# A change to a kernel

A Trainium2 kernel in Tile for eight cores. Each change is traced through the code before it is run; then its result is given, and at the end why.

## The inputs

From the reference program:

~~~python
D_MODEL = 1024
BATCH = 1
SEQ = 256
DEPTH = 2
N_HEADS = 16
HEAD_DIM = D_MODEL // N_HEADS
D_FF = 4 * D_MODEL
N_MIXERS = 2
N_A_LAYERS = (DEPTH + 1) // 2
N_B_LAYERS = DEPTH // 2
NUM_BUCKETS = 32
MAX_DISTANCE = 128
MOBA_BLOCK = 256
MOBA_TOPK = 3
MOBA_Q_CHUNK = 64
DSA_Q_LORA = 256
DSA_KV_LORA = 256
IDX_HEADS = 8
IDX_DIM = 64
DSA_TOPK_MAX = 256
DSA_Q_CHUNK = 128
DSA_IN_DIM = DSA_Q_LORA + DSA_KV_LORA + IDX_DIM + IDX_HEADS
EPS = 1e-6
NEG = -1e30
kernel_name = "hybrid_moba_dsa_decoder"
_drawn_inputs = setup_float32
def setup_float32(seed: int = 0) -> dict:
    key = jax.random.key(0)
    ks = jax.random.split(key, 20)
    D, H, Dh = D_MODEL, N_HEADS, HEAD_DIM
    nrm = lambda k, shape, s: jax.random.normal(k, shape, jnp.float32) * s
    gain = lambda k, shape: 1.0 + 0.05 * jax.random.normal(k, shape, jnp.float32)
    return {
        "x": nrm(ks[0], (BATCH, SEQ, D), 1.0),
        "rel_bias": nrm(ks[1], (NUM_BUCKETS, H), 0.2),
        "ln_attn": gain(ks[2], (DEPTH, D)),
        "ln_mlp": gain(ks[3], (DEPTH, D)),
        "moba_w_qkv": nrm(ks[4], (N_A_LAYERS, D, 3 * D), D ** -0.5),
        "moba_w_o": nrm(ks[5], (N_A_LAYERS, D, D), D ** -0.5),
        "dsa_w_in": nrm(ks[6], (N_B_LAYERS, D, DSA_IN_DIM), D ** -0.5),
        "dsa_g_q": gain(ks[7], (N_B_LAYERS, DSA_Q_LORA)),
        "dsa_g_kv": gain(ks[8], (N_B_LAYERS, DSA_KV_LORA)),
        "dsa_w_uq": nrm(ks[9], (N_B_LAYERS, DSA_Q_LORA, H * Dh), DSA_Q_LORA ** -0.5),
        "dsa_w_qi": nrm(ks[10], (N_B_LAYERS, DSA_Q_LORA, IDX_HEADS * IDX_DIM), DSA_Q_LORA ** -0.5),
        "dsa_w_uk": nrm(ks[11], (N_B_LAYERS, H, Dh, DSA_KV_LORA), DSA_KV_LORA ** -0.5),
        "dsa_w_uv": nrm(ks[12], (N_B_LAYERS, H, DSA_KV_LORA, Dh), DSA_KV_LORA ** -0.5),
        "dsa_w_o": nrm(ks[13], (N_B_LAYERS, H * Dh, D), (H * Dh) ** -0.5),
        "mlp_w_up": nrm(ks[14], (DEPTH, D, D_FF), D ** -0.5),
        "mlp_w_down": nrm(ks[15], (DEPTH, D_FF, D), 0.5 * D_FF ** -0.5),
        "final_norm": gain(ks[16], (D,)),
    }
def setup_float32(seed=0):
    import zlib
    import numpy as np
    out = dict(_drawn_inputs(seed))
    spreads = {}
    factors = {'dsa_g_kv': 3.604}
    for name, (base, spread) in spreads.items():
        noise = np.random.default_rng([zlib.crc32(name.encode()), seed]).standard_normal(out[name].shape)
        drawn = base * np.exp(spread * noise) if base else spread * noise
        out[name] = __import__('jax').numpy.asarray(drawn.astype(out[name].dtype))
    for name, factor in factors.items():
        out[name] = (out[name] * factor).astype(out[name].dtype)
    return out
def setup_inputs():
    return {k: jnp.asarray(v).astype(jnp.bfloat16) for k, v in setup_float32(0).items()}
~~~

## The kernel

This version passes the check below. Parts that the changes do not touch are left out, as marked.

~~~python
import math
import ml_dtypes
import numpy as np
import concourse.bass as bass
from concourse import mybir
BF = mybir.dt.bfloat16
F32 = mybir.dt.float32
A = mybir.AluOpType
AF = mybir.ActivationFunctionType
AX = mybir.AxisListType.X
ALL8 = ("core_a", "core_b", "hbm")
G = [list(range(8))]
NEG = -1e30
EPS = 1e-6
def input_shard_spec():
    return {
        "moba_w_o": (None, None, ALL8),
        "mlp_w_up": (None, None, ALL8),
        "mlp_w_down": (None, ALL8, None),
    }
def _consts():
    eye = np.eye(128, dtype=np.float32)
# ... lines 23 to 29 left out
    rep[:] = np.tile(np.eye(32, dtype=np.float32), (4, 4))
# ... lines 31 to 51 left out
def kernel(tc, ins, outs):
    nc = tc.nc
    E = mybir.EngineType
    with tc.manual_schedule(engines={E.PE, E.Activation, E.DVE}):
        _kernel(tc, nc, ins, outs[0])
def _kernel(tc, nc, ins, out):
# ... lines 58 to 63 left out
    tdram = nc.dram_tensor("bias_scratch", [16, 512], BF)
    mm = nc.tensor.matmul
    V, S, PL = nc.vector, nc.scalar, nc.gpsimd
    H2 = range(2)
    with tc.sbuf_pool(name="sb", bufs=1) as pool, tc.sbuf_pool(name="wk", bufs=2) as wk, \
            tc.psum_pool(name="ps", bufs=7) as pp:
        def ps(shape=(128, 512), dt=F32):
            return pp.tile(list(shape), dt, name="ps", tag="ps")
        def T(shape, dt, name, tag=None):
            return pool.tile(list(shape), dt, name=name, tag=tag or name)
        def W(shape, dt, name, bufs=2):
            return wk.tile(list(shape), dt, name=name, tag=name, bufs=bufs)
        def after(load, gate):
            tc.add_manual_dep(
                load.ins, gate.ins.name,
                mybir.DependencyInfo(mybir.DependencyClass.Sync, mybir.DependencyReason.DATA), reason="load order")
        def in_turn(later, earlier):
            tc.add_manual_dep(
                later.ins, earlier.ins.name,
                mybir.DependencyInfo(mybir.DependencyClass.NoSync, mybir.DependencyReason.DATA), reason="Pool order")
        def sync_load(o, i, gate=None):
            d_ = nc.sync.dma_start(out=o, in_=i)
            if gate is not None:
                after(d_, gate)
            return d_
# ... lines 89 to 105 left out
        def load_qkv(b, gate=None):
            sync_load(wqkv[b][:], ins["moba_w_qkv"][0][:, bass.ds(pid * 128 + b * 1024, 128)]
                      .rearrange("(k p) c -> p k c", p=128), gate)
# ... lines 109 to 114 left out
        pdum = pp.tile([128, 512], F32, name="pdum", tag="pdum", bufs=1)
        def keep_warm(n):
            for _ in range(n):
                mm(pdum[:], zb[:, 0:128], zb[:], start=True, stop=True)
        onesf = T([128, 128], F32, "onesf")
        V.memset(onesf[:], 1.0)
        mhalf = T([128, 2], F32, "mhalf")
        V.memset(mhalf[:], -0.5)
# ... lines 123 to 128 left out
        def rsqrt(dst, src):
            n, w = src.shape
            return PL.tensor_tensor(dst, src, mhalf[0:n, 0:w], op=A.pow)
        rs = T([128, 2], F32, "rs")
        ss = T([128, 4], F32, "ss")
# ... lines 134 to 136 left out
        def transpose_x(t, ks=range(8)):
            for k in ks:
                nc.tensor.transpose(xp[t][k % len(xp[t])][:, k // len(xp[t])], xt[t][:, k * 128:(k + 1) * 128], ident)
        def square_x(t):
            junk = W([128, 1024], BF, "junk", 1)
            S.activation(junk[:, 0:512], xt[t][:, 0:512], AF.Square, scale=1.0 / 32, accum_out=ss[:, t:t + 1])
            V.tensor_tensor_reduce(out=junk[:, 512:1024], in0=xt[t][:, 512:1024], in1=xt[t][:, 512:1024],
                                   scale=1.0 / 1024, scalar=EPS, op0=A.mult, op1=A.add, accum_out=ss[:, 2 + t:3 + t])
        def mean_x(t):
            PL.tensor_tensor(ss[:, 2 + t:3 + t], ss[:, 2 + t:3 + t], ss[:, t:t + 1], op=A.add)
            rsqrt(rs[:, t:t + 1], ss[:, 2 + t:3 + t])
        xT = [[(T([128, 128], BF, f"xh{t}{k}"), T([128, 128], BF, f"xl{t}{k}")) for k in range(8)] for t in H2]
        def split_hi(t, k):
            S.activation(xT[t][k][0][:], xp[t][k % len(xp[t])][:, k // len(xp[t])], AF.Copy, scale=gT[:, k:k + 1])
        def split_lo(t, k):
            V.scalar_tensor_tensor(xT[t][k][1][:], xp[t][k % len(xp[t])][:, k // len(xp[t])], gT[:, k:k + 1], xT[t][k][0][:],
                                   op0=A.mult, op1=A.subtract)
        QT, KT, Vv = [None] * 2, [None] * 2, [None] * 2
        rbc, rd = [None] * 2, [None] * 2
        def row_scale_v(t):
            rd[t] = W([128, 128], F32, "rd")
            V.tensor_scalar(rd[t][:], identf[:], rs[:, t:t + 1], None, op0=A.mult)
        prow = [None] * 2
        def row_scale_mm(t):
            mm(prow[t][:], onesf[:], rd[t][:], start=True, stop=True)
        def row_scale_copy(t):
            rbc[t] = T([128, 128], F32, f"rbc{t}")
            S.copy(rbc[t][:], prow[t][:])
        def project(b, t, p=None, ks=range(8)):
            p = p or ps([128, 128])
            for k in ks:
                for e in H2:
                    if b < 2:
                        mm(p[:], wqkv[b][:, k], xT[t][k][e][:], start=k + e == 0, stop=k + e == 8)
                    else:
                        mm(p[:], xT[t][k][e][:], wqkv[2][:, k], start=k + e == 0, stop=k + e == 8)
            return p
        def finish(b, t, p):
            v = T([128, 128], F32, f"qkv{b}{t}")
            if b == 0:
                V.scalar_tensor_tensor(v[:], p[:], 0.125, rbc[t][:], op0=A.mult, op1=A.mult)
                QT[t] = v
            elif b == 1:
                V.tensor_tensor(v[:], p[:], rbc[t][:], op=A.mult)
                KT[t] = v
            else:
                S.activation(v[:], p[:], AF.Copy, scale=rs[:, t:t + 1])
                Vv[t] = v
        strip = T([128, 2, 256], BF, "strip")
        def scores(t):
            nk = 128 * (t + 1)
            r = []
            for h in H2:
                hs = slice(h * 64, h * 64 + 64)
                p = ps([128, 256])
                for kt in range(t + 1):
                    mm(p[:, kt * 128:(kt + 1) * 128], QT[t][hs], KT[kt][hs], start=kt == 0, stop=False,
                       skip_group_check=True)
                r.append(p)
            for h in H2:
                last = mm(r[h][:, :nk], j128, strip[:, h, 256 - nk:256], start=False, stop=True, skip_group_check=True)
            return r, last
        nms = [T([128, 8], F32, f"nm{t}") for t in H2]
        Ps = [[T([128, 256], F32, f"P{t}{h}") for h in H2] for t in H2]
        PTs = [T([128, 2, 2, 128], F32, f"PT{t}", tag=f"pr{t}") for t in H2]
        def sm_max(t, h, pS):
            nk = 128 * (t + 1)
            V.reduce_max(nms[t][:, h:h + 1], pS[h][:, :nk], axis=AX, negate=True)
        def sm_exp(t, h, pS):
            nk = 128 * (t + 1)
            S.activation(Ps[t][h][:, :nk], pS[h][:, :nk], AF.Exp, bias=nms[t][:, h:h + 1],
                         accum_out=nms[t][:, 2 + h:3 + h])
        def sm_norm(t, h):
            nk = 128 * (t + 1)
            V.reciprocal(nms[t][:, 4 + h:5 + h], nms[t][:, 2 + h:3 + h])
            V.tensor_scalar(Ps[t][h][:, :nk], Ps[t][h][:, :nk], nms[t][:, 4 + h:5 + h], None, op0=A.mult)
        def transpose_p(t):
            for h in H2:
                p = ps([128, 2, 128])
                for kt in range(t + 1):
                    nc.tensor.transpose(p[:, kt], Ps[t][h][:, kt * 128:(kt + 1) * 128], identf[:])
                if h ^ t:
                    S.copy(PTs[t][:, h, :t + 1], p[:, :t + 1])
                else:
                    V.tensor_copy(PTs[t][:, h, :t + 1], p[:, :t + 1])
        oTa, olast = [], []
        def attend(t):
            po = ps([128, 128])
            for h in H2:
                hs = slice(h * 64, h * 64 + 64)
                for kt in range(t + 1):
                    mm(po[hs], Vv[kt][:, hs], PTs[t][:, h, kt], start=kt == 0, stop=kt == t)
            oT = T([128, 2, 128], BF, f"oT{t}")
            S.copy(oT[:, 0], po[:])
            olast.append(V.tensor_tensor(oT[:, 1], po[:], oT[:, 0], op=A.subtract))
            oa = T([128, 8, 2, 128], BF, f"oTa{t}")
# ... lines 233 to 253 left out
        tb2 = T([2, 384], BF, "tb2")
        tcopy = S.copy(tb2[:], ptb[:])
        row_scale_v(0)
        for h in H2:
            s_ = tb2[h:h + 1, 0:256].copy()
            s_ = bass.AP(tensor=s_.tensor, offset=s_.offset, ap=[list(s_.ap[0]), [1, 128], [1, 256]])
            nc.sync.dma_start(out=strip[:, h], in_=s_)
# ... lines 261 to 269 left out
        def load_up(l, gate):
            for k in range(4):
                sync_load(wup[l][:, 2 * k:2 * k + 2], ins["mlp_w_up"][l][256 * k:256 * (k + 1), :]
                          .rearrange("(k p) c -> p k c", p=128), gate)
        def load_down(l, gate, js=range(4)):
            for j in js:
                sync_load(wdn[l][:, j], ins["mlp_w_down"][l][128 * j:128 * (j + 1), :], gate)
# ... lines 277 to 293 left out
        pS, _ = scores(0)
# ... lines 295 to 337 left out
        def split_x(src, gcol, i, t):
            xs = T([128, 2, 128], BF, f"xs{i}{t}")
            S.activation(xs[:, 0], src, AF.Copy, scale=gcol)
            xlast[0] = V.scalar_tensor_tensor(xs[:, 1], src, gcol, xs[:, 0], op0=A.mult, op1=A.subtract)
            return xs
        def gather_x(xs, i, t):
            xa = T([128, 8, 2, 128], BF, f"xa{i}{t}")
            with tc.collective(replica_groups=G, shared_outs=[xa[:]], sems=1, stream=f"half{t}") as cc:
                inc = cc.remote_dma_broadcast_einops(xa[:], xs[:], remote_sem=cc.sems[0], repeat="R p e f -> S p R e f")
                cc.wait_inc(cc.sems[0], inc, acquire=[xa[:]])
            return xa
        def square_T(xT_):
            sq = W([128, 128], F32, "sq")
            S.activation(sq[:] if len(xT_.shape) == 2 else sq[:].rearrange("p (u f) -> p u f", u=2), xT_, AF.Square)
            return sq
        def sum_x(xT_, i, t, sq=None):
            sq = sq or square_T(xT_)
            p = ps([1, 128])
            mm(p[:], onesf[:, 0:1], sq[:], start=True, stop=True)
            s1 = T([1, 128], F32, f"s1{i}{t}")
            S.copy(s1[:], p[:])
            s8 = T([8, 128], F32, f"s8{i}{t}")
            with tc.collective(replica_groups=G, shared_outs=[s8[:]], sems=1, stream=f"sums{i}{t}") as cc:
# ... lines 361 to 366 left out
        def give_x(xT_, t):
            xw = T([128, 8, 16], F32, f"xw{t}")
            with tc.collective(replica_groups=G, shared_outs=[xw[:]], sems=1, stream=f"give{t}") as cc:
                inc = cc.remote_dma_broadcast_einops(xw[:], xT_.rearrange("p (s t) -> p s t", s=8),
                                                     remote_sem=cc.sems[0], rearrange="R p S t -> S p R t")
                in_turn(cc.last_trigger, sent[-1])
                sent.append(cc.last_trigger)
                cc.wait_inc(cc.sems[0], inc, acquire=[xw[:]])
            return xw
        x1a, s81 = [None] * 2, [None] * 2
        pa = [T([128, 2, 9, 64], F32, f"pa{t}") for t in H2]
        def out_proj(t):
            p = ps([128, 128])
            mm(p[:], xo[:, t], ident, start=True, stop=False)
            for k in range(8):
                for e in H2:
                    mm(p[:], wo1[:, k], oTa[t][:, k, e], start=False, stop=k + e == 8)
            xs = split_x(p[:], gown[:, 0:1], 0, t)
            V.tensor_copy(pa[t][:, :, 8], p[:].rearrange("p (u f) -> p u f", u=2))
            x1a[t] = gather_x(xs, 0, t)
        out_proj(0)
        load_down(0, xlast[0], (2, 3))
        pS, _ = scores(1)
# ... lines 390 to 400 left out
        def up0(t, j2, between=None):
# ... lines 402 to 415 left out
            r2 = W([128, 2, 128], F32, "r2")
            V.tensor_tensor(r2[:], r[:], r[:], op=A.mult)
            V.tensor_tensor(hh[:, js, 1], r2[:], hh[:, js, 0], op=A.subtract)
            return last
        def norm2_mm(t):
            p = ps([128, 128])
            mm(p[:], onesf[0:8, :], s81[t][:], start=True, stop=True)
            return p
        def norm2_fin(t, p):
            v = T([128, 128], F32, f"r2bc{t}")
            V.tensor_scalar(v[:], p[:], 1.0 / 1024, EPS, op0=A.mult, op1=A.add)
            V.reciprocal(v[:], v[:])
            r2bc.append(v)
# ... lines 429 to 431 left out
        def down0(t, js, pd):
            for n in range(4):
                for m2 in H2:
                    m = 2 * n + m2
                    for j in js:
                        for e in H2:
                            last = mm(pd[n][:, m2], wdn[0][:, j, m * 128:(m + 1) * 128], hT[t][:, j, e],
                                      start=m2 + j + e == 0, stop=j + e == 4, skip_group_check=True)
            return last
        def scale0(t, n, p):
            return V.tensor_tensor(
                prs[t][:, :, 2 * n:2 * n + 2].rearrange("p u m f -> p m u f"),
                p[:].rearrange("p m (u f) -> p m u f", u=2),
                r2bc[t][:].rearrange("p (u f) -> p u f", u=2).unsqueeze(1).broadcast_to((128, 2, 2, 64)),
                op=A.mult)
        sent = []
        def exchange0(t):
            q = pa[t]
            with tc.collective(replica_groups=G, shared_outs=[q[:, u, 0:8] for u in H2], sems=2,
                               stream=f"half{t}") as cc:
                incs = [cc.remote_dma_broadcast_einops(q[:, u, 0:8], prs[t][:, u], remote_sem=cc.sems[u],
                                                       rearrange="R p S f -> S p R f") for u in H2]
                sent.append(cc.last_trigger)
                for u in H2:
                    cc.wait_inc(cc.sems[u], incs[u], acquire=[q[:, u, 0:8]])
        x2T = [T([128, 128], F32, f"x2T{t}") for t in H2]
        def reduce2(t, u):
            V.tensor_reduce(x2T[t][:, 64 * u:64 * u + 64], pa[t][:, u].rearrange("p r f -> p f r"), axis=AX, op=A.add)
        gate1a = up0(0, 0, lambda: attend(1))
        x3p = T([128, 8, 2, 64], BF, "x3p")
        PL.memset(x3p[:], 0.0)
        s81[0] = sum_x(pa[0][:, :, 8], 0, 0, sq00)
        win = T([128, 8, 584], BF, "win")
        def load_win(ks, gate):
            for k in ks:
                sync_load(win[:, 2 * k:2 * k + 2], ins["dsa_w_in"][0][256 * k:256 * (k + 1), :]
                          .rearrange("(k p) c -> p k c", p=128), gate)
# ... lines 469 to 478 left out
        rsel = T([64, 2, 128], F32, "rsel")
        PL.memset(rsel[:], 0.0)
        wqi = T([128, 2, 512], BF, "wqi")
        sync_load(wqi[:], ins["dsa_w_qi"][0].rearrange("(k p) c -> p k c", p=128), gate1)
# ... lines 483 to 513 left out
        for half in H2:
            for g in range(4):
                s_ = tdram[4 * g:4 * g + 1, bass.ds(240 - 128 * half - pid * 16, 256)].copy()
                s_ = bass.AP(tensor=s_.tensor, offset=s_.offset, ap=[[512, 4], [1, 16], [1, 256]])
                in_turn(sync_load(b1[half * 64:(half + 1) * 64, g], s_, gate3), wuv_load)
        x2a, s82 = [None] * 2, [None] * 2
        for u in H2:
            reduce2(0, u)
        pn = norm2_mm(1)
        up0(1, 1)
        xs = split_x(x2T[0][:], gown[:, 1:2], 1, 0)
        x2a[0] = gather_x(xs, 1, 0)
        wo2 = T([128, 8, 1024], BF, "wo2")
        def load_wo2(ks, gate):
            for k in ks:
                sync_load(wo2[:, k], ins["dsa_w_o"][0][128 * k:128 * (k + 1), :], gate)
        sq0 = square_T(x2T[0][:])
        norm2_fin(1, pn)
        pd = [ps([128, 2, 128]) for _ in range(4)]
        down0(1, (0, 1), pd)
        down0(1, (2, 3), pd)
        for n in range(4):
            scale0(1, n, pd[n])
        exchange0(1)
        gkf = T([128, 2], F32, "gkf")
        gk8 = T([128, 2], F32, "gk8")
        wki = T([128, 8, 2, 64], BF, "wki", tag="wqkv2")
        V.tensor_copy(repf[:], rep[0:64])
        for t in H2:
            V.tensor_copy(rsel[32 * t:32 * t + 32, t], rep[32 * t:32 * t + 32])
        V.tensor_copy(gkf[:], gk[:])
        V.tensor_scalar(gk8[:], gk[:], -0.125, None, op0=A.mult)
        for a_ in H2:
            V.tensor_copy(wki[:, :, a_], win[:, :, 512:576])
        keep_warm(2)
        s82[0] = sum_x(x2T[0][:], 1, 0, sq0)
        keep_warm(1)
        ckv = [None] * 2
        ckvT = T([128, 2, 256], BF, "ckvT")
        def key_index(p, t, us):
            for k in range(8):
                for e in H2:
                    g_ = mm(p[:, us], wki[:, k].rearrange("p a d -> p (a d)"), x2h(t, us, k, e),
                            start=k + e == 0, stop=k + e == 8)
            return g_
        def x2h(t, us, k, e):
            return x2a[0][:, k, e] if t == 0 else x2a[1][:, us.start // 64, k, e]
        kiT = [T([128, 128], F32, f"kiT{t}") for t in H2]
        kn = T([128, 6], F32, "kn")
        kd = [T([128, 128], F32, f"kd{t}") for t in H2]
        rkbc = T([128, 256], F32, "rkbc")
        def key_norm(t, p):
            V.tensor_scalar(kn[:, t:t + 1], p[:], 1.0 / 1024, EPS, op0=A.mult, op1=A.add)
            rsqrt(kn[:, 2 + t:3 + t], kn[:, t:t + 1])
        def key_diag(t):
            V.tensor_scalar(kd[t][:], identf[:], kn[:, 2 + t:3 + t], None, op0=A.mult)
        def key_row(t):
            p = ps([128, 128])
            mm(p[:], onesf[:], kd[t][:], start=True, stop=True)
            S.copy(rkbc[:, t * 128:(t + 1) * 128], p[:])
        def key_eps():
            PL.tensor_scalar(kn[:, 4:6], kn[:, 0:2], EPS, None, op0=A.mult)
        def inv_norm(dst, msq, emx):
            first = PL.tensor_tensor(msq, msq, emx, op=A.add)
            rsqrt(dst, msq)
            return first
        def latent_mm(t):
            p = ps([128, 256])
            for k in range(8):
                if t == 0:
                    mm(p[:], x2a[0][:, k, 0], win[:, k, 256:512], start=k == 0, stop=k == 7)
            for u in range(2 * t):
                for k in range(8):
                    mm(p[64 * u:64 * u + 64], x2a[1][:, u, k, 0], win[:, k, 256:512], start=k == 0, stop=k == 7)
            return p
        def latent_sq(t, p):
            sq = W([128, 256], F32, "sqk", 1)
            a = T([128, 4], F32, f"sk{t}")
            S.activation(sq[:], p[:], AF.Square, scale=1.0 / 16, accum_out=a[:, 0:1])
            return a
        def latent_norm(t, a):
            inv_norm(a[:, 3:4], a[:, 0:1], kn[:, 4 + t:5 + t])
        def latent_fin(t, p, a):
            v = T([128, 256], BF, f"ckv{t}")
            S.activation(v[:], p[:], AF.Copy, scale=a[:, 3:4])
            ckv[t] = v
        def latent_t(t):
            p = ps([128, 2, 128], BF)
            for c in H2:
                nc.tensor.transpose(p[:, c], ckv[t][:, c::2], ident)
            for c in H2:
                S.activation(ckvT[:, c, t * 128:(t + 1) * 128], p[:, c], AF.Copy, scale=gk8[:, c:c + 1])
        x2o = T([128, 8, 2, 32], BF, "x2o")
        s8o = T([8, 32], F32, "s8o")
        V.tensor_copy(x2o[:, :, :, 0:16], x2a[0][:, :, :, bass.ds(pidv * 16, 16)])
        p = ps([128, 128])
        key_index(p, 0, slice(0, 128))
        norm0 = ps([128, 1])
        mm(norm0[:], s82[0][:], onesf[0:8, 0:1], start=True, stop=True)
        S.copy(kiT[0][:], p[:])
        pk0 = latent_mm(0)
        keep_warm(1)
        xs1 = T([128, 2, 128], BF, "xs11")
        x2a[1] = T([128, 2, 8, 2, 64], BF, "xa11")
        xo1 = T([128, 8, 2, 16], BF, "xo1")
        for u in H2:
            us = slice(64 * u, 64 * u + 64)
            reduce2(1, u)
            if u == 0:
                V.tensor_scalar(kn[:, 0:1], norm0[:], 1.0 / 1024, EPS, op0=A.mult, op1=A.add)
                rsqrt(kn[:, 2:3], kn[:, 0:1])
            own1 = xo1[:, 4 * u:4 * u + 4].rearrange("p s e i -> p e s i")
            x2q = x2T[1][:, us].rearrange("p (s i) -> p s i", s=4)
            xsq = xs1[:, :, us].rearrange("p e (s i) -> p e s i", s=4)
            if u:
                S.activation(own1[:, 0], x2q, AF.Copy, scale=gown[:, 1:2])
                V.scalar_tensor_tensor(own1[:, 1], x2q, gown[:, 1:2], own1[:, 0], op0=A.mult, op1=A.subtract)
                V.tensor_copy(xsq, own1)
            else:
                xg = T([128, 64], F32, "xg")
                S.activation(xs1[:, 0, us], x2T[1][:, us], AF.Copy, scale=gown[:, 1:2])
                S.activation(xg[:], x2T[1][:, us], AF.Copy, scale=gown[:, 1:2])
                PL.tensor_tensor(xs1[:, 1, us], xg[:], xs1[:, 0, us], op=A.subtract)
                PL.tensor_copy(own1, xsq)
        with tc.collective(replica_groups=G, shared_outs=[x2o[:, :, :, 16:32], x2a[1][:, 0], x2a[1][:, 1]], sems=3,
                           stream="own") as cc:
            dsts = [x2o[:, :, :, 16:32], x2a[1][:, 0], x2a[1][:, 1]]
            incs = [cc.remote_dma_broadcast_einops(dsts[0], xo1[:],
                                                   remote_sem=cc.sems[0], rearrange="R p S e i -> S p R e i")]
            incs += [cc.remote_dma_broadcast_einops(dsts[1 + u], xs1[:, :, 64 * u:64 * u + 64],
                                                    remote_sem=cc.sems[1 + u], repeat="R p e f -> S p R e f")
                     for u in H2]
            sent.append(cc.last_trigger)
            for d_, s_, i_ in zip(dsts, cc.sems, incs):
                cc.wait_inc(s_, i_, acquire=[d_])
        s82[1] = sum_x(x2T[1][:], 1, 1)
        xw = [give_x(x2T[t][:], t) for t in H2]
        key_diag(0)
        keep_warm(1)
        key_row(0)
        pst = ps([64, 128])
        for t in H2:
            mm(pst[32 * t:32 * t + 32], rep[0:32, 0:32], cmask[:, t * 128:t * 128 + 128], start=True, stop=False,
               skip_group_check=True)
        pq = []
        for c in H2:
            p = ps([128, 32])
            for k in range(8):
                for e in H2:
                    mm(p[:], win[:, k, c * 128:(c + 1) * 128], x2o[:, k, e], start=k + e == 0, stop=k + e == 8)
            pq.append(p)
        pw = ps([64, 8])
        for k in range(8):
            mm(pw[:], x2o[:, k].rearrange("p e t -> p (e t)"), win[:, k, 576:584], start=k == 0, stop=k == 7)
        cqT = T([128, 2, 2, 32], BF, "cqT")
        def split_q(c):
            S.activation(cqT[:, c, 0], pq[c][:], AF.Copy, scale=gT[:, 40 + c:41 + c])
            return V.scalar_tensor_tensor(cqT[:, c, 1], pq[c][:], gT[:, 40 + c:41 + c], cqT[:, c, 0],
                                          op0=A.mult, op1=A.subtract)
        pki = ps([128, 128])
        wi = T([64, 8], F32, "wi")
        split_q(0)
        V.tensor_copy(wi[:], pw[:])
        glast = split_q(1)
        a0 = latent_sq(0, pk0)
        sqT = T([128, 2, 32], F32, "sqT")
        for c in H2:
            S.activation(sqT[:, c], pq[c][:], AF.Square, scale=1.0 / 16)
        key_index(pki, 1, slice(0, 64))
        norm1 = ps([128, 1])
        mm(norm1[:], s82[1][:], onesf[0:8, 0:1], start=True, stop=True)
        wd = T([64, 2, 4, 32], F32, "wd")
        V.tensor_tensor(wd[:], wi[:].rearrange("p (j a) -> p a j", a=2).unsqueeze(3).broadcast_to((64, 2, 4, 32)),
                        repf[0:64, 0:32].unsqueeze(1).unsqueeze(1).broadcast_to((64, 2, 4, 32)), op=A.mult)
        key_norm(1, norm1)
        for t in H2:
            V.tensor_copy(s8o[:, t * 16:(t + 1) * 16], s82[t][:, bass.ds(pidv * 16, 16)])
        key_eps()
        latent_norm(0, a0)
        p = ps([128, 4, 32])
        for c in H2:
            for e in H2:
                for j in range(4):
                    mm(p[:, j], wqi[:, c, j * 128:(j + 1) * 128], cqT[:, c, e], start=c + e + j == 0, stop=c + e == 2,
                       skip_group_check=True)
        qiT = T([128, 128], F32, "qiT")
        S.copy(qiT[:], p[:].rearrange("p j q -> p (j q)"))
        wl = T([128, 2, 4, 32], F32, "wl")
        pwl = ps([128, 2, 32])
        for a_ in H2:
            mm(pwl[:, a_], wd[:, a_].rearrange("p j q -> p (j q)"), repf[0:64, 0:32], start=True, stop=True)
        gate2 = key_index(pki, 1, slice(64, 128))
        S.copy(kiT[1][:], pki[:])
        S.copy(wl[:], pwl[:].unsqueeze(2).broadcast_to((128, 2, 4, 32)))
        key_diag(1)
        load_wo2(range(8), glast)
        load_up(1, gate2)
        load_down(1, gate2)
        gfb = T([64, 256], BF, "gfb")
        s_ = ins["final_norm"][0:256]
        s_ = bass.AP(tensor=s_.tensor, offset=s_.offset, ap=[[0, 16], [256, 4], [1, 256]])
        sync_load(gfb[:], s_, gate2)
        pcs = [ps([128, 256]) for _ in H2]
        def index_scores(t):
            for a_ in H2:
                hs = slice(a_ * 64, a_ * 64 + 64)
                mm(pcs[a_][:, t * 128:(t + 1) * 128], qiT[hs], kiT[t][hs], start=True, stop=True)
        rl = [T([128, 256], F32, f"rl{a_}") for a_ in H2]
        def relu_key(t):
            fs = slice(t * 128, t * 128 + 128)
            for a_ in H2:
                V.scalar_tensor_tensor(rl[a_][:, fs], pcs[a_][:, fs], 0.0, rkbc[:, fs], op0=A.max, op1=A.mult)
        def weigh(t):
            for a_ in H2:
                mm(pst[32 * t:32 * t + 32], wl[:, a_, 0], rl[a_][:, t * 128:t * 128 + 128], start=False, stop=a_ == 1,
                   skip_group_check=True)
        def weigh_all(a_):
            if a_ == 0:
                mm(pall[:], rep[0:32], cmask[:], start=True, stop=False)
            mm(pall[:], wl[:, a_].rearrange("p r q -> p (r q)"), rl[a_][:], start=False, stop=a_ == 1)
        index_scores(0)
        relu_key(0)
        key_row(1)
        index_scores(1)
        prq = ps([32, 1])
        mm(prq[:], s8o[:], epsf[:, 0:1], start=True, stop=False)
        for c in H2:
            mm(prq[:], sqT[:, c], onesf[:, 0:1], start=False, stop=c == 1)
        rq = T([32, 2], F32, "rq")
        S.activation(rq[:, 0:1], prq[:], AF.Copy, bias=EPS * EPS)
        in_turn(rsqrt(rq[:, 1:2], rq[:, 0:1]), sent[-1])
        rqd = T([32, 32], F32, "rqd")
        PL.tensor_scalar(rqd[:], identf[0:32, 0:32], rq[:, 1:2], None, op0=A.mult)
        relu_key(1)
        weigh(0)
        weigh(1)
        p = ps([128, 32])
        mm(p[:], onesf[0:32, :], rqd[:], start=True, stop=True)
        rqb = T([128, 32], F32, "rqb")
        S.copy(rqb[:], p[:])
        cqb = T([128, 2, 32], BF, "cqb")
        PL.tensor_tensor(cqb[:], cqT[:, :, 0], rqb[:].unsqueeze(1).broadcast_to((128, 2, 32)), op=A.mult)
        sw = [T([64, 128], F32, "sw0"), T([64, 128], F32, "sw1")]
        m8 = [T([64, 8 * n], F32, f"m8{n}") for n in (7, 1)]
        cur = pst
        for i in range(7):
            V.max(m8[0][:, 8 * i:8 * i + 8], cur[:])
            V.match_replace(sw[i % 2][:], m8[0][:, 8 * i:8 * i + 8], cur[:], -3e38)
            cur = sw[i % 2]
        V.max(m8[1][:], cur[:])
        pk1 = latent_mm(1)
        latent_fin(0, pk0, a0)
        x2w = T([128, 8, 32], F32, "x2w")
        for t in H2:
            S.copy(x2w[:, :, t * 16:(t + 1) * 16], xw[t][:])
        a1 = latent_sq(1, pk1)
        latent_norm(1, a1)
        latent_t(0)
        qnT = T([128, 8, 32], BF, "qnT")
        p = ps([128, 8, 32])
        for j in range(8):
            for c in H2:
                mm(p[:, j], wuq[:, c, j * 128:(j + 1) * 128], cqb[:, c], start=c == 0, stop=c == 1)
        S.copy(qnT[:], p[:])
        pall = ps([128, 256])
        weigh_all(0)
        latent_fin(1, pk1, a1)
        qlT = T([128, 2, 8, 2, 32], BF, "qlT", tag="wqkv1")
        for a_ in H2:
            p = ps([128, 2, 8, 32])
            for c in H2:
                for j in range(8):
                    mm(p[:, c, j], wuk[a_ * 64:(a_ + 1) * 64, j, c::2],
                       qnT[a_ * 64:(a_ + 1) * 64, j], start=True, stop=True)
            S.copy(qlT[:, :, :, a_], p[:])
        weigh_all(1)
        latent_t(1)
        qlTf = qlT[:].rearrange("p c j a q -> p c (j a q)")
        pl, Pg = [], []
        nm = T([128, 12], F32, "nm2")
        def logits(g):
            p = ps([128, 256])
            for c in H2:
                mm(p[:], qlTf[:, c, g * 128:(g + 1) * 128], ckvT[:, c], start=c == 0, stop=False)
            mm(p[:], j1, b1[:, g], start=False, stop=True)
            pl.append(p)
        mrg = T([128, 64], F32, "mrg")
        thr = T([128, 1], F32, "thr")
        p = ps([128, 2, 56])
        for t in H2:
            mm(p[:, t], rsel[:, t], m8[0][:], start=t == 0, stop=True, skip_group_check=True)
        m56 = T([128, 2, 56], F32, "m56")
        S.copy(m56[:], p[:])
        psc = T([128, 256], F32, "psc")
        S.copy(psc[:], pall[:])
        V.tensor_tensor(mrg[:, 16:64], m56[:, 0, 8:56], m56[:, 1, 55:7:-1], op=A.max)
        p = ps([128, 2, 8])
        for t in H2:
            mm(p[:, 1 - t], rsel[:, t], m8[1][:], start=t == 0, stop=True, skip_group_check=True)
        V.tensor_tensor(mrg[:, 0:16].rearrange("p (t f) -> p t f", t=2), m56[:, :, 0:8], p[:, :, ::-1], op=A.max)
        V.tensor_reduce(thr[:], mrg[:], axis=AX, op=A.min)
        unsel = T([128, 256], BF, "unsel")
        V.tensor_scalar(unsel[:], psc[:], thr[:], -NEG, op0=A.is_lt, op1=A.mult)
        for g in range(4):
            logits(g)
        p3 = []
        for mh in H2:
            p = ps([128, 4, 32])
            mm(p[:].rearrange("p m t -> p (m t)"), identf[:], x2w[:, 4 * mh:4 * mh + 4].rearrange("p m t -> p (m t)"),
               start=True, stop=False, skip_group_check=True)
            p3.append(p)
        keep_warm(1)
        def masked(g):
            L = W([128, 256], F32, "L", 4)
            V.tensor_tensor_reduce(out=L[:], in0=pl[g][:], in1=unsel[:], scale=1.0, scalar=3e38,
                                   op0=A.add, op1=A.min, accum_out=nm[:, g:g + 1])
            P = W([128, 256], BF, "Pb", 4)
            S.activation(P[:], L[:], AF.Exp, scale=-1.0, bias=nm[:, g:g + 1], accum_out=nm[:, 4 + g:5 + g])
            Pg.append(P)
        P2T = T([128, 2, 4, 128], BF, "P2T", tag="wqkv0")
        olT = T([128, 2, 512], BF, "olT", tag="hT1")
        o2T = T([128, 8, 32], BF, "o2T")
        def norm_p(g):
            V.tensor_scalar(Pg[g][:], Pg[g][:], nm[:, 8 + g:9 + g], None, op0=A.mult)
        def inv_p(g):
            V.reciprocal(nm[:, 8 + g:9 + g], nm[:, 4 + g:5 + g])
        def trans_p(g):
            pt = ps([128, 2, 128], BF)
            for t in H2:
                nc.tensor.transpose(pt[:, t], Pg[g][:, t * 128:(t + 1) * 128], ident)
            return pt
        def copy_p(g, pt, act):
            (S.copy if act else V.tensor_copy)(P2T[:, :, g], pt[:])
        def mix(gp):
            fs = slice(gp * 256, gp * 256 + 256)
            for c in H2:
                p = ps([128, 256])
                for t in H2:
                    mm(p[:], ckv[t][:, c::2], P2T[:, t].rearrange("p g r -> p (g r)")[:, fs],
                       start=t == 0, stop=t == 1)
                if c:
                    S.activation(olT[:, c, fs], p[:], AF.Copy, scale=gkf[:, c:c + 1])
                else:
                    V.tensor_scalar(olT[:, c, fs], p[:], gkf[:, c:c + 1], None, op0=A.mult)
        def heads(gp):
            p = ps([128, 4, 32])
            for h in range(8 * gp, 8 * gp + 8):
                a_, j = h % 2, h // 2
                for c in H2:
                    mm(p[a_ * 64:(a_ + 1) * 64, j - 4 * gp], wuv[:, h, c], olT[:, c, h * 32:(h + 1) * 32],
                       start=c == 0, stop=c == 1)
            V.tensor_copy(o2T[:, 4 * gp:4 * gp + 4], p[:])
        def project2(kh, mh):
            for m in range(4):
                for k in range(4 * kh, 4 * kh + 4):
                    mm(p3[mh][:, m], wo2[:, k, (4 * mh + m) * 128:(4 * mh + m + 1) * 128], o2T[:, k],
                       start=False, stop=kh == 1 and k == 7, skip_group_check=True)
        for g in range(3):
            masked(g)
        inv_p(0)
        norm_p(0)
        pt0 = trans_p(0)
        masked(3)
        inv_p(1)
        norm_p(1)
        pt1 = trans_p(1)
        copy_p(0, pt0, True)
        inv_p(2)
        norm_p(2)
        pt2 = trans_p(2)
        copy_p(1, pt1, True)
        inv_p(3)
        norm_p(3)
        pt3 = trans_p(3)
        copy_p(2, pt2, False)
        copy_p(3, pt3, False)
        mix(0)
        mix(1)
        heads(0)
        heads(1)
        project2(0, 0)
        project2(1, 0)
        x3a = []
        x3q = x3p[:].rearrange("p m t (i c) -> p m t i c", c=4)
        sq = T([128, 8, 32], F32, "tsq")
        def send_x3(mh):
            x3s = T([128, 4, 32], BF, f"x3s{mh}")
            V.tensor_tensor(x3s[:], p3[mh][:],
                            gT[:, 24 + 4 * mh:28 + 4 * mh].unsqueeze(2).broadcast_to((128, 4, 32)), op=A.mult)
            xa = T([128, 8, 4, 32], BF, f"x3a{mh}", tag=f"xa0{mh}")
            with tc.collective(replica_groups=G, shared_outs=[xa[:]], sems=1, stream=f"x3{mh}") as cc:
                inc = cc.remote_dma_broadcast_einops(xa[:], x3s[:], remote_sem=cc.sems[0],
                                                     repeat="R p e f -> S p R e f")
                cc.wait_inc(cc.sems[0], inc, acquire=[xa[:]])
            x3a.append(xa)
        def spread_x3(mh):
            S.activation(sq[:, 4 * mh:4 * mh + 4], p3[mh][:], AF.Square)
            for c in (2 * mh, 2 * mh + 1):
                m0 = 2 * (c % 2)
                src = p3[mh][:, m0:m0 + 2].rearrange("p m (t i) -> p m t i", t=2)
                V.tensor_copy(x3q[:, 2 * c:2 * c + 2, :, :, c], src)
        def residual(t):
            for m in range(8):
                mm(p4[t][:, (m % 2) * 128:(m % 2 + 1) * 128], x3p[:, m, t], ident,
                   start=m == 0, stop=False, skip_group_check=True)
        def select(t):
            for c in range(4):
                mm(p4[t][:], sel[:, c], pa1[t][:, c * 256:(c + 1) * 256], start=False, stop=c == 3,
                   skip_group_check=True)
        send_x3(0)
        project2(0, 1)
        project2(1, 1)
        send_x3(1)
        for mh in H2:
            spread_x3(mh)
        keep_warm(4)
        r3g = T([128, 2], F32, "r3g")
        sr = T([128, 32], F32, "tsr")
        V.tensor_reduce(sr[:], sq[:].rearrange("p m t -> p t m"), axis=AX, op=A.add)
        def norm3():
            p = ps([16, 2])
            for t in H2:
                mm(p[:, t:t + 1], sr[:, t * 16:(t + 1) * 16], onesf[:, 0:1], start=True, stop=True)
            r3 = T([16, 2], F32, "r3")
            V.tensor_scalar(r3[:], p[:], 1.0 / 1024, EPS, op0=A.mult, op1=A.add)
            V.reciprocal(r3[:], r3[:])
            with tc.collective(replica_groups=G, shared_outs=[r3g[:]], sems=1, stream="norm") as cc:
                inc = cc.remote_dma_broadcast_einops(r3g[:], r3[:], remote_sem=cc.sems[0], repeat="R p f -> S (R p) f")
                cc.wait_inc(cc.sems[0], inc, acquire=[r3g[:]])
        S.activation(warm[:, 1:2], onesf[:, 0:1], AF.Sqrt)
        h1 = T([128, 4, 2, 128], BF, "h1", tag="hT0")
        blkf = T([64, 64], F32, "blkf")
        V.tensor_copy(blkf[:], blk)
        pj = [ps([128, 256]) for _ in range(4)]
        for mh in H2:
            if mh:
                norm3()
            for j in range(4):
                for k in range(4):
                    mm(pj[j][:].rearrange("p (r i) -> p r i", r=8), wup[1][:, 4 * mh + k, j * 128:(j + 1) * 128],
                       x3a[mh][:, :, k], start=mh + k == 0, stop=mh + k == 4)
                if mh:
                    r = W([128, 2, 128], F32, "r")
                    S.activation(r[:].rearrange("p t (r i) -> p r t i", r=8),
                                 pj[j][:].rearrange("p (r t i) -> p r t i", r=8, t=2), AF.Relu)
                    V.tensor_tensor(h1[:, j], r[:], r[:], op=A.mult)
        pa1 = [T([128, 1024], BF, f"pa1{t}", tag=f"xt{t}") for t in H2]
        def exchange1(t, nh, fs):
            q = pa1[t]
            with tc.collective(replica_groups=G, shared_outs=[q[:, fs]], sems=1, stream=f"half{(t + nh) % 2}") as cc:
                inc = cc.remote_dma_broadcast_einops(q[:, fs], pr1s[t][:, fs], remote_sem=cc.sems[0],
                                                     rearrange="R (S q) f -> S (R q) f")
                cc.wait_inc(cc.sems[0], inc, acquire=[q[:, fs]])
        pr1s = []
        for t in H2:
            pr1 = T([128, 1024], BF, f"pr1{t}", tag=f"pr{t}")
            pr1s.append(pr1)
            for ns in (((0, 1, 2, 3),), ((0, 1), (2, 3)))[t]:
                pq_ = [ps([128, 256]) for _ in ns]
                order = [(j, n) for n in range(len(ns)) for j in range(4)] if t else \
                    [(j, n) for j in range(4) for n in range(len(ns))]
                for j, n in order:
                    mm(pq_[n][:], h1[:, j, t], wdn[1][:, j, ns[n] * 256:ns[n] * 256 + 256], start=j == 0, stop=j == 3)
                for n, p in zip(ns, pq_):
                    fs = slice(n * 256, n * 256 + 256)
                    if n % 2:
                        V.tensor_scalar(pr1[:, fs], p[:], r3g[:, t:t + 1], None, op0=A.mult)
                    else:
                        S.activation(pr1[:, fs], p[:], AF.Copy, scale=r3g[:, t:t + 1])
                if t:
                    exchange1(t, ns[0] // 2, slice(ns[0] * 256, ns[0] * 256 + 512))
# ... lines 985 to 987 left out
        for t in H2:
# ... lines 989 to 1001 left out
            V.reciprocal(r4[:, 2:3], r4[:, 1:2])
            V.scalar_tensor_tensor(yt[:], p4[t][:], r4[:, 2:3], gfb[:], op0=A.mult, op1=A.mult)
            ya = T([64, 8, 256], BF, f"ya{t}", tag=f"xa1{t}")
            parts = [slice(0, 64)] if t == 0 else [slice(0, 32), slice(32, 64)]
# ... lines 1006 to 1016 left out
~~~

## The check

Each version is built for the chip and then run in the instruction-level simulator with its race detector on. The run must end, and the outputs must be finite and agree with the reference within bounds. A version can fail by a data race, a semaphore race, a deadlock, NaN or inf, wrong values, a read of memory that it has not written, or a refusal by the build. The simulator fills memory that was never written with NaN and refuses most reads of bytes that still belong to an earlier tile. Tile gives a tile its slot at its first write; tiles of one tag take their slots in the order in which the code first writes them, while other ready work may be reordered; a deadlock over slots is found when the kernel is built.

## Change 1, to the kernel above

~~~diff
--- before.py
+++ after.py
@@ -713,28 +713,29 @@
         s_ = ins["final_norm"][0:256]
         s_ = bass.AP(tensor=s_.tensor, offset=s_.offset, ap=[[0, 16], [256, 4], [1, 256]])
         sync_load(gfb[:], s_, gate2)
-        pcs = [ps([128, 256]) for _ in H2]
+        pcs = [ps([128, 2, 128]) for _ in H2]
         def index_scores(t):
             for a_ in H2:
                 hs = slice(a_ * 64, a_ * 64 + 64)
-                mm(pcs[a_][:, t * 128:(t + 1) * 128], qiT[hs], kiT[t][hs], start=True, stop=True)
-        rl = [T([128, 256], F32, f"rl{a_}") for a_ in H2]
+                mm(pcs[t][:, a_], qiT[hs], kiT[t][hs], start=True, stop=True)
+        rl = T([128, 2, 256], F32, "rl")
         def relu_key(t):
             fs = slice(t * 128, t * 128 + 128)
-            for a_ in H2:
-                V.scalar_tensor_tensor(rl[a_][:, fs], pcs[a_][:, fs], 0.0, rkbc[:, fs], op0=A.max, op1=A.mult)
+            V.scalar_tensor_tensor(rl[:, :, fs], pcs[t][:], 0.0, rkbc[:, fs].unsqueeze(1).broadcast_to((128, 2, 128)),
+                                   op0=A.max, op1=A.mult)
         def weigh(t):
             for a_ in H2:
-                mm(pst[32 * t:32 * t + 32], wl[:, a_, 0], rl[a_][:, t * 128:t * 128 + 128], start=False, stop=a_ == 1,
+                mm(pst[32 * t:32 * t + 32], wl[:, a_, 0], rl[:, a_, t * 128:t * 128 + 128], start=False, stop=a_ == 1,
                    skip_group_check=True)
         def weigh_all(a_):
             if a_ == 0:
                 mm(pall[:], rep[0:32], cmask[:], start=True, stop=False)
-            mm(pall[:], wl[:, a_].rearrange("p r q -> p (r q)"), rl[a_][:], start=False, stop=a_ == 1)
+            mm(pall[:], wl[:, a_].rearrange("p r q -> p (r q)"), rl[:, a_], start=False, stop=a_ == 1)
         index_scores(0)
         relu_key(0)
         key_row(1)
         index_scores(1)
+        weigh(0)
         prq = ps([32, 1])
         mm(prq[:], s8o[:], epsf[:, 0:1], start=True, stop=False)
         for c in H2:
@@ -745,14 +746,7 @@
         rqd = T([32, 32], F32, "rqd")
         PL.tensor_scalar(rqd[:], identf[0:32, 0:32], rq[:, 1:2], None, op0=A.mult)
         relu_key(1)
-        weigh(0)
         weigh(1)
-        p = ps([128, 32])
-        mm(p[:], onesf[0:32, :], rqd[:], start=True, stop=True)
-        rqb = T([128, 32], F32, "rqb")
-        S.copy(rqb[:], p[:])
-        cqb = T([128, 2, 32], BF, "cqb")
-        PL.tensor_tensor(cqb[:], cqT[:, :, 0], rqb[:].unsqueeze(1).broadcast_to((128, 2, 32)), op=A.mult)
         sw = [T([64, 128], F32, "sw0"), T([64, 128], F32, "sw1")]
         m8 = [T([64, 8 * n], F32, f"m8{n}") for n in (7, 1)]
         cur = pst
@@ -768,6 +762,14 @@
             S.copy(x2w[:, :, t * 16:(t + 1) * 16], xw[t][:])
         a1 = latent_sq(1, pk1)
         latent_norm(1, a1)
+        p = ps([128, 32])
+        mm(p[:], onesf[0:32, :], rqd[:], start=True, stop=True)
+        rqb = T([128, 32], F32, "rqb")
+        S.copy(rqb[:], p[:])
+        cqb = T([128, 2, 32], BF, "cqb")
+        PL.tensor_tensor(cqb[:], cqT[:, :, 0], rqb[:].unsqueeze(1).broadcast_to((128, 2, 32)), op=A.mult)
+        pall = ps([128, 256])
+        weigh_all(0)
         latent_t(0)
         qnT = T([128, 8, 32], BF, "qnT")
         p = ps([128, 8, 32])
@@ -775,8 +777,6 @@
             for c in H2:
                 mm(p[:, j], wuq[:, c, j * 128:(j + 1) * 128], cqb[:, c], start=c == 0, stop=c == 1)
         S.copy(qnT[:], p[:])
-        pall = ps([128, 256])
-        weigh_all(0)
         latent_fin(1, pk1, a1)
         qlT = T([128, 2, 8, 2, 32], BF, "qlT", tag="wqkv1")
         for a_ in H2:
~~~

### Trace

1. The diff, in order.
 - `pcs` changes from two `[128, 256]` tiles indexed by `a_` to two `[128, 2, 128]` tiles indexed by `t`. Each is 1024 bytes of one bank, tag `ps`.
 - `index_scores(t)` now writes `pcs[t][:, a_]`.
 - `rl` changes from two `[128, 256]` F32 tiles to one `[128, 2, 256]` tile.
 - `relu_key(t)` becomes one VectorE instruction with a broadcast `rkbc`.
 - `weigh` and `weigh_all` index `rl[:, a_, ...]`.
 - `weigh(0)` moves to just before `prq`.
 - The `rqb`/`cqb` block moves behind `latent_norm(1, a1)`.
 - `pall` and `weigh_all(0)` move ahead of `latent_t(0)`.

2. `pcs` shapes and the zero region. `index_scores(0)` with a_=0 writes `pcs[0][:, 0]`, columns 0 to 127; a_=1 writes columns 128 to 255. Both have `start=True`. Does the second start damage the first? A first matmul clears the written-bits of the whole 2 KiB bank, but not the data. Each half is a complete group of one matmul and nothing later accumulates into it, so the values survive the clearing.

3. Which rows of the array do these matmuls use? `hs = slice(a_ * 64, a_ * 64 + 64)`, and both operands are `qiT[hs]` and `kiT[t][hs]`. For a_=0 the contraction is over partitions 0 to 63, row tile at 0. For a_=1 it is over partitions 64 to 127, row tile at 64. The output has 128 partitions, so all four quadrants are written by both.
 - Old targets: a_=0 went to bank `pcs[0]` and a_=1 to `pcs[1]`, for t=0 and for t=1. Each bank saw a single row tile throughout.
 - New targets: with t=0, row tile 0 writes `pcs[0][:, 0]` and row tile 64 writes `pcs[0][:, 1]`. A tile is at most one bank here, so the two land in the same bank and the same four quadrants. With t=1 the same happens in `pcs[1]`.

4. Can the two matmuls of step 3 overlap? They are neighbours in the PE stream of `index_scores(t)`, with no instruction of another engine between them and no dependence in data: the column ranges are disjoint. The Trainium skill's tensor engine page says that matmuls on different row groups run concurrently, with starts about 4 ns apart, even though they finish in program order. Queue order therefore does not keep the second from writing while the first still streams its 128 columns.

5. Is a shared bank harmful then? The Trainium skill's PSUM page says that different row tiles may not access one PSUM bank at the same time, that software must synchronise them, and that two such writes into one bank and quadrant raise a collision from 4 fp32 columns per matmul up. Here each writes 128 columns. Disjoint columns do not help, because the conflict is by bank and quadrant.

6. Does the scheduler add a wait? Two TensorE instructions on one bank get queue order only, and row tiles are the stated exception to that being enough: the stated advice is to give each row tile its own PSUM tile. No line in `index_scores` adds a dependency, and `in_turn` and `after` are not called there. The suspicion stands: an unordered pair of writes into one bank, once for t=0 and again for t=1.

7. Comparison with the other 64-row users. `scores` takes a new `p = ps([128, 256])` for each h before using `QT[t][hs]`. The `qlT` loop takes a new `ps([128, 2, 8, 32])` for each `a_`. Those keep row tiles in separate banks. The changed `pcs` is the one printed place of this kind that puts row tiles 0 and 64 into one bank.

8. `relu_key`. The output `rl[:, :, fs]` is `[128, 2, 128]` in SBUF, in0 is `pcs[t][:]` of the same shape, and in1 is `rkbc[:, fs]` with a middle step of 0. Only one tensor input comes from PSUM, which VectorE allows. Who writes `rkbc`? `key_row(0)` writes 0 to 127 earlier, and `key_row(1)` writes 128 to 255 before `relu_key(1)`. The indices agree: (a_, key) of the old tiles maps to `rl[:, a_, key]`.

9. `weigh(0)` moved up. It reads `rl[:, a_, 0:128]`, written by `relu_key(0)`, and `wl`, copied before. It adds to `pst[0:32]`, whose start came from the `cmask` matmul with `start=True` in that quadrant. `weigh(1)` adds in partitions 32 to 63, another quadrant. Values unchanged.

10. The moved `rqb` block. `rqd` is still written by Pool before its matmul in code. `cqb` is read first by the `qnT` matmuls, which still follow it. For a cycle: the PE matmul needs `rqd`, which needs ScalarE's `rq`, issued before `latent_fin(0, ...)`; ScalarE's `rqb` copy then needs only that matmul. No loop forms.

11. PSUM slots (7). At the first matmul of the `qnT` tile, the possible holders are `pk1`, the `rqb` tile, `pall`, the `latent_t(0)` tile and `qnT`'s own: five. `pk0` is freed by `latent_fin(0, pk0, a0)` and `pst` by the first `match_replace`, neither of which needs a later PE instruction. `pall` lives until the `psc` copy as earlier, so slots do not deadlock.

12. `weigh_all(0)` needs `rl[:, 0]` for both t, and both `relu_key` calls precede it. `pall` has one accumulation group, with `weigh_all(1)` later. `rl` takes 2048 bytes per partition, the same as the two old tiles.

13. Weighing. The shapes, values, slots and moved reads hold. The fault is the pair of row-tile writes into one `pcs[t]` bank, met first at `index_scores(0)`, adjacent in the stream on every schedule. The race detector is expected to report it as a PSUM bank conflict; wrong values would rank behind that. The forecast is a data race. The remaining doubt is whether the simulator models row tiles overlapping.

Verdict before the run: it fails with a data race (chance of passing: 12 in 100).

### Result

The version failed with a data race.

~~~text
concourse.bass_interp.WorkerRaceCondition: Worker process crashed during simulation: 1 (exit code 1), 2 (exit code 1), 3 (exit code 1), 4 (exit code 1), 5 (exit code 1), 6 (exit code 1), 7 (exit code 1)
Worker 1 raised bass_rust.PsumBankConflict: PSUM bank conflict (core 0): PE WRITE(ps_1217) and the earlier PE WRITE(ps_1217) both use PSUM bank 5, partitions 0-31, and nothing orders them: the earlier instruction is PE instruction #1100 and engine PE is only synchronized with PE instructions through #1065. PSUM collision: two Tensor Engine matmuls from different row tiles (stationary operands at SBUF partitions 0 and 64, tiling mode 64x128) write the same PSUM bank quadrant (partitions 0-127 and 0-127) without ordering. The PE array runs different row tiles of one tiling mode concurrently; on  [cut]
Prior Instruction I-1220 :  PE Matmult wait:S[Activation_88]>=62 out=[dt.float32@ps_1217_set:[[256, 128], [1, 128]]] in=[dt.float32@kiT0_978_set:[[128, 64], [1, 128]], dt.float32@qiT_1174_set:[[128, 64], [1, 128]]] start_tensor_calc=True stop_tensor_calc=True tile_size=(64, 128) tile_position=(0, 0)  layer=timed_kernel
Current Instruction I-1221 :  PE Matmult out=[dt.float32@ps_1217_set+128:[[256, 128], [1, 128]]] in=[dt.float32@kiT0_978_set+8192:[[128, 64], [1, 128]], dt.float32@qiT_1174_set+8192:[[128, 64], [1, 128]]] start_tensor_calc=True stop_tensor_calc=True tile_size=(64, 128) tile_position=(64, 0)  update:S[PE_88]+=2 layer=timed_kernel
Prior Instruction Traceback:
File "kernel.py", line 56, in kernel
_kernel(tc, nc, ins, outs[0])
File "kernel.py", line 734, in _kernel
index_scores(0)
File "kernel.py", line 720, in index_scores
mm(pcs[t][:, a_], qiT[hs], kiT[t][hs], start=True, stop=True)
~~~

## Trying a fix

Steps 3 to 6 found this fault. `ps_1217` in bank 5 is `pcs[0]`; prior I-1220, PE instruction #1100, has `tile_position=(0, 0)`, current I-1221 `(64, 0)`. Full-height operands, with zeros in the other half of `qiT`, give both matmuls one row tile. The message is cut.

~~~diff
--- before.py
+++ after.py
@@ -479,4 +479,6 @@
         rsel = T([64, 2, 128], F32, "rsel")
         PL.memset(rsel[:], 0.0)
+        qiT = T([128, 2, 128], F32, "qiT")
+        PL.memset(qiT[:], 0.0)
         wqi = T([128, 2, 512], BF, "wqi")
         sync_load(wqi[:], ins["dsa_w_qi"][0].rearrange("(k p) c -> p k c", p=128), gate1)
@@ -697,6 +699,7 @@
                     mm(p[:, j], wqi[:, c, j * 128:(j + 1) * 128], cqT[:, c, e], start=c + e + j == 0, stop=c + e == 2,
                        skip_group_check=True)
-        qiT = T([128, 128], F32, "qiT")
-        S.copy(qiT[:], p[:].rearrange("p j q -> p (j q)"))
+        for a_ in H2:
+            hs = slice(a_ * 64, a_ * 64 + 64)
+            S.copy(qiT[hs, a_], p[hs].rearrange("p j q -> p (j q)"))
         wl = T([128, 2, 4, 32], F32, "wl")
         pwl = ps([128, 2, 32])
@@ -717,6 +720,5 @@
         def index_scores(t):
             for a_ in H2:
-                hs = slice(a_ * 64, a_ * 64 + 64)
-                mm(pcs[t][:, a_], qiT[hs], kiT[t][hs], start=True, stop=True)
+                mm(pcs[t][:, a_], qiT[:, a_], kiT[t][:], start=True, stop=True)
         rl = T([128, 2, 256], F32, "rl")
         def relu_key(t):
~~~

Both matmuls of each `pcs[t]` now contract over 128 partitions, so queue order suffices for their shared bank. The other half of `qiT[:, a_]` is zero and `kiT[t]` is fully written and finite, so the sums keep their values. `qiT` grows by 512 bytes per partition, and Pool gains one early memset that the copies must follow. Space and a second fault behind the first one are the remaining, small risks. Chance of passing: 88 in 100.

The patched version was refused by the build.

~~~text
ValueError: Not enough space for pool "wk" with 15 kb per partition, max_allocated=0 in MemoryType.SB. There was 14.5625 kb per partition left
Pool allocated at kernel.py:68
~~~

### A second try, on top of the first

The first try's race is not reached, so this run neither confirms nor refutes its cause; the patch fell short on space. The build stops at pool "wk", which needs 15 kb per partition where 14.5625 kb are left, a lack of 448 bytes. The first patch made `qiT` `[128, 2, 128]` F32, 1024 bytes instead of 512, under a tag of its own; before it 15.0625 kb were left, enough by 64 bytes. A repair has to hold the zero-padded tile without new bytes. `strip` is `[128, 2, 256]` BF, also 1024 bytes, and among the printed lines it is last read by `scores(1)`, which stands before the `qiT` memset. That the left-out lines read it no later is likely. Taking its tag fits exactly and frees another 1024 bytes that `qiT` had for itself.

~~~diff
--- before.py
+++ after.py
@@ -479,5 +479,5 @@
         rsel = T([64, 2, 128], F32, "rsel")
         PL.memset(rsel[:], 0.0)
-        qiT = T([128, 2, 128], F32, "qiT")
+        qiT = T([128, 2, 128], F32, "qiT", tag="strip")
         PL.memset(qiT[:], 0.0)
         wqi = T([128, 2, 512], BF, "wqi")
~~~

With the shared tag 15.5625 kb should be left for "wk", above its 15. The Pool memset is the new tile's first write and waits for the matmuls of `scores(1)`, which depend on nothing later, so no loop over the slot should form. The matmuls keep one row tile per bank. A left-out late use of `strip`, or a second fault that the race hid, remains the risk; both look unlikely. Chance of passing: 87 in 100.

The patched version passed the check.

The run confirms that the row-tile race is gone, that `qiT` fits under the tag `strip`, and that the outputs agree; the patched version was not run on a chip. It cures the fault and keeps one `relu_key` instruction per `t`. It gives up the 64-row tiling of the two matmuls of each `t`, and adds a Pool memset and a second ScalarE copy. The second try guessed that left-out lines read `strip` no later; those lines are not printed, but the passed check bears the guess out. No other printed place needs mending.

## Why change 1 failed

The deciding rule stands on the Trainium skill's PSUM page: different row tiles may not access one PSUM bank at the same time, and software has to order them, because queue order does not. Before the change each `pcs[a_]` bank saw one row tile only. A chip would be harmed: that page reports error 1004 for such writes at four or more fp32 columns per matmul, and here there are 128.

The trace in hindsight. Steps 3 to 6 decided it and hold. The run settles the doubt in step 13: the race detector does report unordered writes from different row tiles here.

The slot reasoning of step 11 holds as well: `pq`, `pcs` and the `key_row(1)` and `prq` tiles, which it does not list, also have tag `ps`, but their last readers on ScalarE and VectorE come earlier in the code and need no later PE instruction.

The refused first try adds a point about SBUF: the equal sizes found in step 12 for `rl` left the failing version only 64 bytes per partition to spare, so the patched version places the larger `qiT` on bytes that another tile had finished with.

To carry over. When a change merges the outputs of matmuls whose operands start at different partitions (here row tiles 0 and 64) into one PSUM bank, check whether anything but PE queue order separates them; disjoint columns of one bank do not.
